# A change to a kernel

A Trainium2 kernel in Tile. Each change is traced through the code before it is run; then its result is given, and at the end why.

## The inputs

From the reference program:

~~~python
D_MODEL = 1024
BATCH = 1
SEQ = 256
DEPTH = 2
DEC_BATCH = 1
DEC_SEQ = 1024
PAST_LEN = 512
GRID_W = 64
HEAD_DIM = 64
BRANCH_W = 512
A_HEADS = BRANCH_W // HEAD_DIM
A_KV_HEADS = 2
A_KV_W = A_KV_HEADS * HEAD_DIM
A_WINDOW = 128
A_BLOCK = 128
B_HEADS = BRANCH_W // HEAD_DIM
NB_ROWS = 8
NB_COLS = 16
NB_QCOLS = 16
NB_KCOLS = 32
LRU_WIDTH = BRANCH_W
LRU_BLOCKS = 8
LRU_BW = LRU_WIDTH // LRU_BLOCKS
LRU_C = 8.0
CONV_W = 4
N_BRANCH = 3
Q_BLOCK = 128
ROPE_BASE = 10000.0
EPS = 1e-6
NEG_INF = -1e30
IN_SPLITS = (BRANCH_W, A_KV_W, A_KV_W, BRANCH_W,
             BRANCH_W, BRANCH_W, BRANCH_W, BRANCH_W,
             LRU_WIDTH, LRU_WIDTH,
             D_MODEL, D_MODEL, D_MODEL)
IN_COLS = sum(IN_SPLITS)
IN_OFFSETS = tuple(int(v) for v in np.cumsum(IN_SPLITS)[:-1])
kernel_name = "hybrid_diffusion_prefix_trunk_step"
~~~

The reference program's inputs, by name, type and shape:

~~~text
x_prompt: float32 [1, 256, 1024]
x_sample: float32 [1, 1024, 1024]
cache_ka: float32 [1, 2, 512, 2, 64]
cache_va: float32 [1, 2, 512, 2, 64]
cache_kb: float32 [1, 2, 512, 8, 64]
cache_vb: float32 [1, 2, 512, 8, 64]
state_lru: float32 [1, 2, 2, 512]
c: float32 [1, 1024]
c_ctx: float32 [1024]
norm_g: float32 [2, 1024]
w_ada: float32 [2, 1024, 3072]
b_ada: float32 [2, 3072]
w_in: float32 [2, 1024, 7424]
a_q_norm: float32 [2, 64]
a_k_norm: float32 [2, 64]
a_sink: float32 [2, 8]
b_q_norm: float32 [2, 64]
b_k_norm: float32 [2, 64]
b_rpb: float32 [2, 8, 15, 31]
lru_conv_w: float32 [2, 4, 512]
lru_conv_b: float32 [2, 512]
lru_wa: float32 [2, 2, 8, 64, 64]
lru_ba: float32 [2, 2, 512]
lru_wx: float32 [2, 2, 8, 64, 64]
lru_bx: float32 [2, 2, 512]
lru_lambda: float32 [2, 2, 512]
w_branch: float32 [2, 3, 512, 1024]
w_out: float32 [2, 1024, 1024]
~~~

## The kernel

This version passes the check below. Parts that the changes do not touch are left out, as marked.

~~~python
import heapq
from collections import deque
import numpy as np
import concourse.bass as bass
import concourse.tile as tile
from concourse import mybir
F32 = mybir.dt.float32
F32R = mybir.dt.float32r
AF = mybir.ActivationFunctionType
ALU = mybir.AluOpType
AX = mybir.AxisListType
P = 128
D = 1024
KD = D // P
NLAT = 1024
NCTX = 256
NTOK = NLAT + NCTX
NPAST = 512
DEPTH = 2
GRID_W = 64
ROWS = NLAT // GRID_W
HD = 64
CHUNKS = ((0, 512), (512, 512), (1024, 256))
EPS = 1e-6
NEG = -1e30
NKB = (NTOK + NPAST) // P
O_AQ, O_AK, O_AV, O_AG = 0, 512, 640, 768
O_BQ, O_BK, O_BV, O_BG = 1280, 1792, 2304, 2816
O_CX, O_CG = 3328, 3840
O_GATE = 4352
R_NG, R_BADA, R_CW, R_CB, R_BA, R_BX, R_LAM, R_ST, R_QN = 0, 8, 32, 48, 52, 60, 68, 76, 84
NROWS = 88
INS = ['x_prompt', 'x_sample', 'cache_ka', 'cache_va', 'cache_kb', 'cache_vb', 'state_lru', 'c', 'c_ctx',
# ... lines 34 to 37 left out
def shape_constants():
# ... lines 39 to 50 left out
    rs = np.clip(r - 4, 0, ROWS - 8)
    row_ok = (kr[None] >= rs[:, None]) & (kr[None] < rs[:, None] + 8)
    dc = 8 * dd[None] + kc[None] - c[:, None]
    col_ok = (dc >= -8) & (dc <= 7)
    mask_b = np.stack([np.where(row_ok & col_ok, 0.0, NEG), np.where(row_ok, 0.0, NEG)], axis=1)
    blk = np.kron(np.eye(2), np.ones((HD, HD))) / HD
    sel = np.zeros((P, 2))
    for j in range(4):
        sel[32 * j, 0] = sel[32 * j + 1, 1] = 1.0
    const = np.concatenate([np.eye(P), blk, np.ones((P, P)) / D, mask_a, sel], axis=1)
    return {"k_const": const.astype(np.float32), "k_rope": rope,
# ... lines 62 to 68 stand in the diff
        self.n = 0
        self.soon = []
        self.marks = {}
        self.need = deque()
        self.spare = deque()
        self.open = None
        self.ahead = None
        self.banks = ("d",)
        self.bank = 0
    def later(self, delay, fn):
        self.n += 1
        heapq.heappush(self.soon, (self.now + delay, self.n, fn))
    def next_bank(self):
        self.bank += 1
        return self.banks[self.bank % len(self.banks)]
    def settle(self):
        while self.soon:
            self.now = max(self.now, self.soon[0][0])
# ... lines 87 to 96 left out
        return next((fn for _, fn in q if hasattr(fn, "load")), None)
# ... lines 98 to 106 left out
    def fetch(self):
        for q in (self.need, self.spare):
            fn = self.loads(q)
            if fn is not None:
                t = q[0][0]()
                if t is not None and t <= self.now + 5000:
                    self.ahead = fn
                    fn.load()
                    return
# ... lines 116 to 129 left out
    def run(self, chains=(), drain=False):
# ... lines 131 to 133 left out
        while True:
# ... lines 135 to 145 left out
            if not chains and not self.need and self.open is None and not (drain and (self.spare or self.soon)):
# ... lines 147 to 149 left out
            if not chains and not self.need and self.open is None and not (drain and (self.spare or self.soon)):
                return
            t = [at(c) for c in chains] + [q[0][0]() for q in (self.need, self.spare) if q]
            t = [x for x in t if x is not None and x > self.now] + [x[0] for x in self.soon[:1]]
            assert t, "nothing can proceed"
            self.now = min(t)
def trunk(nc, tc, ctx, I, K, O):
    PSUM = bass.MemoryType.PSUM
    DRAM = bass.MemoryType.DRAM
    W = Weave()
    def pool(name, **kw):
        return tc.tile_pool(name=name, bufs=1, reuse_waits="tile", **kw)
    cp = ctx.enter_context(pool("const"))
    wp = ctx.enter_context(pool("weights"))
    dp = ctx.enter_context(tc.tile_pool(name="dram", bufs=1, space=DRAM))
    pp = ctx.enter_context(tc.tile_pool(name="psum", bufs=1, space=PSUM))
# ... lines 166 to 171 stand in the diff
        nc.tensor.matmul(out, a, b, start=start, stop=stop)
        n = 1
        for d in b.shape[1:]:
            n *= d
        W.now += max(n, 256) / 2.4 * (4 if a.dtype == F32 else 1) + 3
    def transpose(out, x, idn):
        nc.tensor.transpose(out, x, idn)
        W.now += 110
    def always():
        return 0.0
    def exp_ln(x):
        nc.scalar.add_instruction(mybir.InstLoadActFuncSet(
            name=nc.get_next_instruction_name(), engine=mybir.EngineType.Activation, act_func_set_id=EXP_LN,
            ins=[nc.scalar.lower_ap(x)], outs=[]))
    cst = cp.tile([P, 386], F32, name="cst")
# ... lines 187 to 189 left out
    fill = cp.tile([P, 2], F32, name="fill")
    nc.vector.memset(fill[:, 0:1], EPS)
    nc.vector.memset(fill[:, 1:2], 1e-37)
    eps_c, tiny_c = fill[:, 0:1], fill[:, 1:2]
    def dram(name):
        return dp.tile([P, NTOK], F32, name=name)
    x_d = [[dram(f"x_d{l}_{k}") for k in range(KD)] for l in range(DEPTH)]
    y_d = [[[dram(f"y_d{l}_{b}_{f}") for f in range(4)] for b in range(3)] for l in range(DEPTH)]
    g_d = [[[dram(f"g_d{l}_{b}_{f}") for f in range(KD)] for b in range(3)] for l in range(DEPTH)]
    s_d = [[[dram(f"s_d{l}_{b}_{f}") for f in range(4)] for b in range(3)] for l in range(DEPTH)]
    q_d = [[[dp.tile([HD, 2, 2, NTOK], F32, name=f"q_d{l}_{b}_{p}") for p in range(4)] for b in range(2)]
           for l in range(DEPTH)]
    k_d = [[[dp.tile([P, 2, NTOK + NPAST], F32, name=f"k_d{l}_{b}_{p}") for p in range(4 if b else 1)]
            for b in range(2)] for l in range(DEPTH)]
    v_d = [[[dp.tile([P, NTOK // P, 2, 2, HD], F32, name=f"v_d{l}_{b}_{p}") for p in range(4 if b else 1)]
            for b in range(2)] for l in range(DEPTH)]
# ... lines 206 to 212 stand in the diff
        q(rows[R_CW:R_CW + 16], I["lru_conv_w"][l].rearrange("j (f p) -> (j f) p", p=P))
        for r0, src in ((R_BA, I["lru_ba"]), (R_BX, I["lru_bx"]), (R_LAM, I["lru_lambda"])):
            q(rows[r0:r0 + 8], src[l].rearrange("d (f p) -> (d f) p", p=P))
        q(rows[R_ST:R_ST + 8], I["state_lru"][0, l].rearrange("d (f p) -> (d f) p", p=P))
        for i, nm in enumerate(("a_q_norm", "a_k_norm", "b_q_norm", "b_k_norm")):
            for h in range(2):
                q(rows[R_QN + i:R_QN + i + 1, h * HD:(h + 1) * HD], I[nm][l:l + 1])
        sk = cp.tile([P, 2, 8], F32, name=f"sink{l}")
        q(sk[:, 0], I["a_sink"][l:l + 1].to_broadcast([P, 8]))
        sink.append(sk)
        crows.append(rows)
    def derived(l):
        rows = crows[l]
        pt = ps_tile("t", f"colps{l}")
        transpose(pt[:, :NROWS], rows[:NROWS], ident[:NROWS, :NROWS])
        ct = cp.tile([P, NROWS], F32, name=f"colT{l}")
        nc.vector.tensor_copy(ct, pt[:, :NROWS])
# ... lines 230 to 237 stand in the diff
        nc.vector.tensor_scalar(dc[:, 12:20], ct[:, R_BX:R_BX + 8], 0.5, None, ALU.mult)
        lam = ct[:, R_LAM:R_LAM + 8]
        tmp = cp.tile([P, 40], F32, name=f"sp{l}", tag="sp")
        y, z, z2, acc, mx = (tmp[:, 8 * i:8 * i + 8] for i in range(5))
        nc.vector.tensor_scalar(mx, lam, -1.0, None, ALU.mult)
        nc.vector.tensor_tensor(y, lam, mx, ALU.min)
        nc.scalar.activation(y, y, AF.Exp)
        nc.vector.tensor_scalar(z, y, 2.0, None, ALU.add)
        nc.vector.reciprocal(z, z)
        nc.vector.tensor_tensor(z, z, y, ALU.mult)
        nc.vector.tensor_tensor(z2, z, z, ALU.mult)
        nc.vector.tensor_scalar(acc, z2, 1.0 / 17, 1.0 / 15, ALU.mult, ALU.add)
        for n in (13, 11, 9, 7, 5, 3, 1):
            nc.vector.tensor_tensor(acc, acc, z2, ALU.mult)
            nc.vector.tensor_scalar(acc, acc, 1.0 / n, None, ALU.add)
        nc.vector.tensor_tensor(acc, acc, z, ALU.mult)
        nc.vector.tensor_scalar(mx, mx, 0.0, None, ALU.max)
        nc.vector.scalar_tensor_tensor(acc, acc, 2.0, mx, ALU.mult, ALU.add)
        nc.vector.tensor_scalar(dc[:, 20:28], acc, -8.0, None, ALU.mult)
        nc.vector.tensor_scalar(dc[:, 28:36], acc, 8.0, None, ALU.mult)
    mod = [cp.tile([P, 24, 2], F32, name=f"mod{l}") for l in range(DEPTH)]
    sl = cp.tile([P, 16], F32, name="sl")
    def silu_cond(ap):
        rows = ap.tile([16, P], F32, tag="crow", name="crow")
        nc.scalar.dma_start(rows[0:8], I["c"][0].rearrange("(k p) -> k p", p=P))
        nc.scalar.dma_start(rows[8:16], I["c_ctx"].rearrange("(k p) -> k p", p=P))
        pt = ps_tile("t", "cps")
        transpose(pt[:, :16], rows, ident[:16, :16])
        cc = ap.tile([P, 16], F32, tag="ccol", name="ccol")
        nc.vector.tensor_copy(cc, pt[:, :16])
        nc.scalar.activation(sl, cc, AF.Exp, scale=-1.0)
        nc.vector.tensor_scalar(sl, sl, 1.0, None, ALU.add)
        nc.vector.reciprocal(sl, sl)
        nc.vector.tensor_tensor(sl, sl, cc, ALU.mult)
    def cond_columns(ap):
        sT = ap.tile([P, KD, 32], F32, tag="sT", name="sT")
# ... lines 274 to 297 stand in the diff
        b = colT[l][:, R_BADA + 4 * n:R_BADA + 4 * n + 4]
        nc.vector.tensor_tensor(mod[l][:, 4 * n:4 * n + 4], pt[:, 0:8].rearrange("p (f i) -> p f i", i=2),
                                b.unsqueeze(2).to_broadcast([P, 4, 2]), ALU.add)
        for f in range(4 * n, 4 * n + 4):
            if 8 <= f < 16:
# ... lines 303 to 316 stand in the diff
        return dcol[l][:, 52 + 2 * k + i:53 + 2 * k + i]
    def scol(l, k, i):
        return mod[l][:, k, i:i + 1]
    def load_w(w, c0, name):
# ... lines 321 to 330 stand in the diff
        nc.gpsimd.tensor_sub(lo, r, f32(hi))
        return [(hi[:, k], lo[:, k]) for k in range(4)]
    def split(hi, lo, x):
        nc.scalar.copy(hi, x)
        nc.vector.tensor_sub(lo, x, f32(hi))
    def product(ps, Wt, X):
        n = len(Wt)
        for k in range(n):
            (wh, wl), (xh, xl) = Wt[k], X[k]
            mm(ps, wh, xh, k == 0, False)
            mm(ps, wh, xl, False, False)
            mm(ps, wl, xh, False, k == n - 1)
            if k < n - 1:
                yield
    def job(w, c0, chunks, rhs, evac, name, before=None):
        Wt = []
        def load():
            if not Wt:
                Wt.extend(load_w(w, c0, f"w{name}"))
        def run():
            if before is not None:
                before()
            for ci in chunks:
                N = CHUNKS[ci][1]
                ps = ps_tile(W.next_bank(), f"{name}_{ci}")
                yield from product(ps[:, :N], Wt, rhs(ci))
                evac(ci, ps[:, :N])
                yield
        run.load = load
        return run
    def cols_of(H, ci, perm=False):
        c0, N = CHUNKS[ci]
        if not perm or c0 >= NLAT:
            return [(a[:, c0:c0 + N], b[:, c0:c0 + N]) for a, b in H]
        a0 = c0 // P
# ... lines 366 to 371 stand in the diff
        nc.scalar.activation(tmp, rs, AF.Square)
        nc.vector.scalar_tensor_tensor(tmp, ms, EPS, tmp, ALU.add, ALU.mult)
        nc.vector.tensor_scalar(tmp, tmp, -0.5, 1.5, ALU.mult, ALU.add)
        nc.vector.tensor_tensor(rs, rs, tmp, ALU.mult)
    def sum_squares(l, ci, xs, acc, add):
        N = CHUNKS[ci][1]
        for k in range(KD):
            dst = acc if k == 0 else cp.tile([P, 512], F32, tag="g2", name=f"nsq{l}_{ci}_{k}", bufs=3)
            nc.scalar.activation(dst[:, :N], xs[k][:, :N], AF.Square)
            if k:
                add(acc[:, :N], acc[:, :N], dst[:, :N])
    def token_rstd(l, ci, acc):
        N = CHUNKS[ci][1]
        ps = ps_tile("o", f"nps{l}_{ci}")
        mm(ps[:, :N], ones_d, acc[:, :N], True, True)
# ... lines 387 to 401 stand in the diff
            nc.scalar.activation(hh, t[:, :N], AF.Identity, bias=scol(l, k, cond))
            nc.vector.scalar_tensor_tensor(hl, t[:, :N], scol(l, k, cond), f32(hh), ALU.add, ALU.subtract)
        W.mark(("H", l, ci), 6000)
    def norm_chunk(l, ci, xs, H, sp):
        acc = sp.tile([P, 512], F32, tag="nacc", name=f"nacc{l}_{ci}")
        sum_squares(l, ci, xs, acc, nc.gpsimd.tensor_add)
        def finish():
            token_rstd(l, ci, acc)
            norm_apply(l, ci, xs, acc, H)
            W.mark(("x free", l - 1, ci))
        W.later(6000, finish)
    def h_tiles(hp, l):
        return [(hp.tile([P, NTOK], F32R, name=f"hh{l}_{k}", tag=f"hh{k}"),
                 hp.tile([P, NTOK], F32R, name=f"hl{l}_{k}", tag=f"hl{k}")) for k in range(KD)]
    def lru(l, H, rp):
        w_in = I["w_in"][l]
        dc, ct = dcol[l], colT[l]
        segs = ((0, 0, NLAT), (NLAT + 3, NLAT, NCTX))
        L = NTOK + 3
        tiles = {}
# ... lines 422 to 427 left out
        def cx_evac(f):
            def evac(ci, ps):
                c0, N = CHUNKS[ci]
                o = c0 + 2 if c0 < NLAT else c0 + 5
                nc.scalar.copy(tiles["cx", f][:, o:o + N], ps)
                if ci == 2:
                    W.mark(("cx", l, f), 1000)
# ... lines 435 to 439 left out
        def conv(f):
# ... lines 441 to 456 left out
            xh = rp.tile([P, L], F32R, tag="xh", name=f"xh{l}_{f}")
            xl = rp.tile([P, L], F32R, tag="xl", name=f"xl{l}_{f}")
# ... lines 459 to 461 left out
            tiles["at", f] = W.now + T["cv"]
        yield W.when(("cx", l, 0))
        conv(0)
        for f in range(4):
            yield tiles["at", f]
            gh, gl, xc, xh, xl = tiles[f]
            R = [rp.tile([P, NTOK], F32, tag="lR", name=f"lR{l}_{f}_{d}", bufs=3) for d in range(2)]
            J = [rp.tile([P, NTOK], F32, tag="lJ", name=f"lJ{l}_{f}_{d}", bufs=2) for d in range(2)]
            def gate(g, d, ci):
                c0, N = CHUNKS[ci]
                o = c0 if c0 < NLAT else c0 + 3
                ps = ps_tile("s", f"lg{l}_{f}_{d}_{g}_{ci}")
# ... lines 474 to 480 left out
            A, S = [], []
# ... lines 482 to 486 left out
            for d in range(2):
                nc.scalar.activation(R[d], R[d], AF.Ln, bias=1.0)
                nc.scalar.activation(R[d], R[d], AF.Exp, scale=-1.0)
                A.append(rp.tile([P, NTOK], F32, tag="lA", name=f"lA{l}_{f}_{d}", bufs=2))
                nc.scalar.activation(A[d], R[d], AF.Exp, scale=dc[:, 20 + 4 * d + f:21 + 4 * d + f])
                S.append(rp.tile([P, NTOK], F32, tag="lS", name=f"lS{l}_{f}_{d}", bufs=2))
# ... lines 493 to 504 left out
            exp_ln(S[0])
            for d in range(2):
                nc.scalar.activation(S[d], S[d], AF.Ln, bias=tiny_c, scale=0.25)
                nc.scalar.activation(S[d], S[d], AF.Exp, scale=0.5)
                for o, c0, N in segs:
                    nc.vector.scalar_tensor_tensor(J[d][:, c0:c0 + N], J[d][:, c0:c0 + N], 1.0, xc[:, o:o + N],
                                                   ALU.add, ALU.mult)
                nc.vector.tensor_tensor(S[d], S[d], J[d], ALU.mult)
                st = ct[:, R_ST + 4 * d + f:R_ST + 4 * d + f + 1]
                for o, c0, N in segs:
                    a, u, h = A[d][:, c0:c0 + N], S[d][:, c0:c0 + N], R[d][:, c0:c0 + N]
                    if d:
                        a, u, h = a[:, ::-1], u[:, ::-1], h[:, ::-1]
                    nc.vector.tensor_tensor_scan(h, a, u, st if c0 < NLAT else 0.0, ALU.mult, ALU.add)
                e = NTOK - 1 if d == 0 else NLAT
                dma(O[6][0, l, d, f * P:(f + 1) * P].rearrange("(p o) -> p o", o=1), R[d][:, e:e + 1])
            nc.vector.tensor_add(R[0], R[0], R[1])
# ... lines 522 to 534 stand in the diff
               for b in range(3) for f in range(KD)]
        out += [((lambda chunks=(0, 1, 2), b=b, f=f, o=o: gate_job(l, H, o + f * P, s_d[l][b][f],
                                                                   f"sg{l}_{b}_{f}{chunks[0]}", b == 1, chunks)))
                for b, o in ((2, O_CG), (1, O_BG), (0, O_AG)) for f in range(4)]
        return out
    def attention(l, H, ap):
        w_in = I["w_in"][l]
        loaded = []
        def qk_norm(ps, N, gain, rope_c0, name, then):
            raw = ap.tile([P, 512], F32, tag="qraw", name=f"{name}_raw", bufs=2)
            sq = ap.tile([P, 512], F32, tag="qsq", name=f"{name}_sq", bufs=2)
            nc.scalar.activation(sq[:, :N], ps, AF.Square)
            nc.vector.tensor_scalar(raw[:, :N], ps, gain, None, ALU.mult)
# ... lines 548 to 562 stand in the diff
                    dma(cs, K["k_rope"][:, :, rope_c0:rope_c0 + N])
                    nc.vector.stream_shuffle(rs, raw, [(i + 16) % 32 for i in range(32)])
                    nc.gpsimd.tensor_tensor(rs, rs, cs[:, 1], ALU.mult)
                    nc.gpsimd.tensor_tensor(raw, raw, cs[:, 0], ALU.mult)
                    nc.gpsimd.tensor_add(raw, raw, rs)
                then(raw[:, :N])
            W.later(T["ms"], finish)
        def to_dram(x, N, name, put, psum=False):
# ... lines 571 to 582 left out
        def k_jobs(br, p, cond):
            name = f"{br}{l}_{p}"
            perm, rope = br == 1, br == 0
            c0w = O_BK + p * P if br else O_AK
            h0 = 2 * p if br else 0
            out = O[4] if br else O[2]
            def start():
                t = ap.tile([P, 4, P], F32, tag="qraw", name=f"kc{name}", bufs=2)
                src = I["cache_kb"] if br else I["cache_ka"]
                dma(t, src[0, l, :, h0:h0 + 2].rearrange("(j p) h d -> p j (h d)", p=P))
                def cached():
                    pt = ps_tile("t", f"kct{name}")
# ... lines 595 to 598 left out
            def evac(ci, ps):
                c0, N = CHUNKS[ci]
                def then(kn):
                    if c0 >= NLAT:
                        def to_tokens():
                            pt = ps_tile("t", f"kt{name}")
                            for j in range(2):
                                transpose(pt[:, j * P:(j + 1) * P], kn[:, j * P:(j + 1) * P], ident)
                            ko = ap.tile([P, 2, P], F32, tag="Y", name=f"ko{name}", bufs=2)
                            nc.scalar.copy(ko, pt[:, :2 * P].rearrange("p (j m) -> p j m", j=2))
                            dma(out[0, l, :, h0:h0 + 2].rearrange("(j p) h d -> p j (h d)", p=P), ko)
                        W.later(T["tok"], to_tokens)
                    to_dram(kn, N, f"k{name}_{ci}", k_put(br, p, c0, N))
                    W.mark(("K", br, l, p, ci), 4000)
                qk_norm(ps, N, dcol[l][:, 2 * br + 1:2 * br + 2], c0 if rope and c0 < NLAT else None,
                        f"k{name}_{ci}", then)
            W.need.append((cond, job(w_in, c0w, (0, 1, 2), lambda ci: cols_of(H, ci, perm), evac, f"k{name}", start)))
        def v_jobs(br, p, cond):
            name = f"{br}{l}_{p}"
            perm = br == 1
            c0w = O_BV + p * P if br else O_AV
            h0 = 2 * p if br else 0
            out = O[5] if br else O[3]
            def evac(ci, ps):
                c0, N = CHUNKS[ci]
                vr = ap.tile([P, 512], F32, tag="qraw", name=f"vr{name}_{ci}", bufs=2)
                nc.scalar.copy(vr[:, :N], ps)
                def finish():
                    pt = ps_tile("t", f"vt{name}_{ci}")
                    nb = N // P
                    for j in range(nb):
                        transpose(pt[:, j * P:(j + 1) * P], vr[:, j * P:(j + 1) * P], ident)
                    src = pt[:, :N].rearrange("p (j h d) -> p j h d", j=nb, h=2)
                    st = ap.tile([P, 4, 2, 2, HD], F32R, tag="stage", name=f"vs{name}_{ci}", bufs=2)
                    split(st[:, :nb, :, 0], st[:, :nb, :, 1], src)
                    dma(v_d[l][br][p][:, c0 // P:c0 // P + nb], f32(st[:, :nb]))
                    if c0 >= NLAT:
                        vo = ap.tile([P, 2, P], F32, tag="Y", name=f"vo{name}", bufs=2)
                        nc.scalar.copy(vo, pt[:, :2 * P].rearrange("p (j m) -> p j m", j=2))
                        dma(out[0, l, :, h0:h0 + 2].rearrange("(j p) h d -> p j (h d)", p=P), vo)
                    W.mark(("V", br, l, p, ci), 4000)
                W.later(T["v"], finish)
            W.need.append((cond, job(w_in, c0w, (0, 1, 2), lambda ci: cols_of(H, ci, perm), evac, f"v{name}")))
        def q_jobs(br, p, cond):
            name = f"{br}{l}_{p}"
            perm, rope = br == 1, br == 0
            c0w = (O_BQ if br else O_AQ) + p * P
            def evac(ci, ps):
                c0, N = CHUNKS[ci]
                def put(h, part):
                    dma(q_d[l][br][p][:, h, :, c0:c0 + N], part)
                def then(qn):
                    to_dram(qn, N, f"q{name}_{ci}", put)
                    W.mark(("Q", br, l, p, ci), 4000)
                qk_norm(ps, N, dcol[l][:, 2 * br:2 * br + 1], c0 if rope and c0 < NLAT else None,
                        f"q{name}_{ci}", then)
            W.need.append((cond, job(w_in, c0w, (0, 1, 2), lambda ci: cols_of(H, ci, perm), evac, f"q{name}")))
        class Keys:
# ... lines 657 to 661 left out
            def load_k(c):
                src = k_d[l][c.br][c.p]
# ... lines 664 to 668 left out
            def load_v(c):
                h0 = 2 * c.p if c.br else 0
                t = ap.tile([P, 4, 2, HD], F32, tag="qraw", name=f"vc{c.name}", bufs=2)
                src = I["cache_vb"] if c.br else I["cache_va"]
# ... lines 673 to 688 left out
                t = ap.tile([P, 2, 384], F32, tag="bias", name=f"bias{c.name}_{x}", bufs=2)
# ... lines 690 to 695 left out
        class Group:
# ... lines 697 to 705 left out
            def blocks(g, t):
# ... lines 707 to 717 left out
            def score(g, s, i):
# ... lines 719 to 729 left out
                pt = ap.tile([P, 7 * P], F32, tag="Pr", name=f"P{g.name}_{u}", bufs=2 * BEHIND + 2)
# ... lines 731 to 745 left out
                else:
                    m0 = P if tt == 0 else 0
# ... lines 748 to 797 left out
            def finish(g):
# ... lines 799 to 805 left out
                Y = ap.tile([P, 256], F32, tag="Y", name=f"Y{g.name}", bufs=2)
# ... lines 807 to 825 left out
        def chain(groups):
            o_free = [0.0]
            after = {g: h.keys for g, h in zip(groups, groups[1:])}
            def step(i, s, prev):
                cur = groups[i] if i < len(groups) else None
                t0 = 0.0
                if cur is not None:
                    cur.score(s, 0)
                    t0 = W.now + T["t0"]
                scored = cur is None
                if prev is not None:
# ... lines 837 to 841 left out
                    for j, bank in enumerate(bk):
                        yield h.soft[r]
                        pq = h.to_keys(r, j, bank, kbs)
                        tb = W.now + T["tb"]
# ... lines 846 to 875 left out
            first = groups[0].keys
# ... lines 877 to 911 left out
        before = []
# ... lines 913 to 925 left out
    def merge_jobs(l, mp, zpool, rest, swap):
        Y, Z, acc, gated, gate = {}, [], [], {}, {}
# ... lines 928 to 959 left out
        def evac(b, k):
            def run(ci, ps):
                c0, N = CHUNKS[ci]
                g = gate[b, k][:, c0:c0 + N]
                z = acc[k][:, c0:c0 + N]
                if b == 2:
                    nc.vector.scalar_tensor_tensor(z, g, 1.0, ps, ALU.add, ALU.mult)
                else:
                    nc.vector.scalar_tensor_tensor(g, g, 1.0, ps, ALU.add, ALU.mult)
                    nc.gpsimd.tensor_add(z, z, g)
                if b == 0:
                    split(Z[k][0][:, c0:c0 + N], Z[k][1][:, c0:c0 + N], z)
                    if ci == 2:
                        W.mark(("Z", l, k), 3000)
            return run
        def start(b, k):
            load_gate(b, k)
            if b == 2:
                acc.append(mp.tile([P, NTOK], F32, tag="acc", name=f"acc{l}_{k}") if k == KD - 1 else
                           zpool().tile([P, NTOK], F32, tag="z", name=f"acc{l}_{k}", bufs=2 * KD))
            if b == 0:
                Z.append(tuple(zpool().tile([P, NTOK], F32R, tag="z", name=f"z{l}_{k}_{i}", bufs=2 * KD)
# ... lines 982 to 995 left out
    def output_jobs(l, ci, Z, xp, then):
        c0, N = CHUNKS[ci]
        cond = 0 if c0 < NLAT else 1
        xs = []
        def evac(k):
            def run(_, ps):
                xt = xp.tile([P, 512], F32, tag="x", name=f"xo{l}_{ci}_{k}", bufs=8)
                dma(xt[:, :N], x_d[l][k][:, c0:c0 + N])
                nc.vector.scalar_tensor_tensor(xt[:, :N], ps, gcol(l, k, cond), xt[:, :N], ALU.mult, ALU.add)
                if l + 1 < DEPTH:
                    dma(x_d[l + 1][k][:, c0:c0 + N], xt[:, :N])
                xs.append(xt)
                if k == KD - 1:
                    then(xs)
            return run
# ... lines 1011 to 1013 left out
    def write_out(ci, xs):
        c0, N = CHUNKS[ci]
        def block(j, h):
            def run():
                pt = ps_tile("t", f"yo{ci}_{j}_{h}")
                for k in range(4):
                    transpose(pt[:, k * P:(k + 1) * P], xs[4 * h + k][:, j * P:(j + 1) * P], ident)
                t = cp.tile([P, 512], F32, tag="g2", name=f"yot{ci}_{j}_{h}", bufs=3)
                nc.scalar.copy(t, pt)
                dst = O[1][0, c0 + j * P:c0 + (j + 1) * P] if c0 < NLAT else O[0][0, j * P:(j + 1) * P]
                dma(dst[:, h * 512:(h + 1) * 512], t)
                if j == N // P - 1 and h == 1:
                    W.mark(("x free", DEPTH - 1, ci))
            return run
        for j in range(N // P):
            for h in range(2):
                W.later(1500 + 700 * (2 * j + h), block(j, h))
    def input_load(ci, sp):
        c0, N = CHUNKS[ci]
# ... lines 1033 to 1053 stand in the diff
        t_d = dp.tile([8, 16, 3, 31 * 8], F32, name="t_d")
        z = cp.tile([16, 248], F32, tag="g2", name="bz", bufs=3)
        nc.vector.memset(z, 0.0)
# ... lines 1057 to 1074 stand in the diff
    with tc.manual_schedule(engines={mybir.EngineType.PE}):
        sides = ("left", "right")
        hcm = pool("h0", side=sides[0])
        H = h_tiles(hcm.__enter__(), 0)
        W.banks = ("d", "t")
        jobs = gate_jobs(0, H)
        with pool("start", side=sides[1]) as sp:
            tk = input_load(0, sp)
# ... lines 1083 to 1118 stand in the diff
            W.banks = ("d",)
            with pool(f"att{l}", side=there) as ap:
                W.run([attention(l, H, ap)])
                W.settle()
            W.banks = ("d", "s", "t")
            with pool(f"m{l}", side=there) as mp:
                zcm = pool(f"z{l}", side=here)
                def swap():
                    hcm.__exit__(None, None, None)
                    M["z"] = zcm.__enter__()
                    yield
                M = {}
                merge, Z = merge_jobs(l, mp, lambda: M["z"], [j() for j in jobs[-3:]], swap)
                W.spare.extend(merge)
                W.run(drain=True)
            if l + 1 < DEPTH:
                hcm = pool(f"h{l + 1}", side=there)
                H = h_tiles(hcm.__enter__(), l + 1)
                jobs = gate_jobs(l + 1, H)
# ... lines 1138 to 1158 left out
def kernel(**inputs):
# ... lines 1160 to 1162 left out
    ins = {k: np.ascontiguousarray(inputs[k]) for k in INS}
# ... lines 1164 to 1169 left out
~~~

## The check

Each version is built for the chip and then run in the instruction-level simulator with its race detector on. The run must end, and the outputs must be finite and agree with the reference within bounds. A version can fail by a data race, a semaphore race, a deadlock, NaN or inf, wrong values, a read of memory that it has not written, or a refusal by the build. The simulator fills memory that was never written with NaN and refuses most reads of bytes that still belong to an earlier tile. Tile gives a tile its slot at its first write; tiles of one tag take their slots in the order in which the code first writes them, while other ready work may be reordered; a deadlock over slots is found when the kernel is built.

## Change 1, to the kernel above

~~~diff
--- before.py
+++ after.py
@@ -62,7 +62,7 @@
             "k_maskb": mask_b.astype(np.float32)}
 EXP_LN = 6
 BEHIND = 2
-T = dict(ms=1800, v=1500, tok=3000, scale=1000, t0=2600, tb=2000, o=2000, soft=7000, pace=9000, lg=600, lr=8000, cv=9500, le=4000)
+T = dict(aa=2, ab=3, ap=1600, ac=2500, ms=1800, v=1500, tok=3000, scale=1000, t0=2600, tb=2000, o=2000, soft=7000, pace=9000, lg=600, lr=8000, cv=9500, le=4000)
 class Weave:
     def __init__(self):
         self.now = 0.0
@@ -166,6 +166,9 @@
     def ps_tile(tag, name):
         return pp.tile([P, 512], F32, tag=tag, name=name, bufs={"d": 2, "s": 3, "t": 2, "o": 1}[tag])
     dma = nc.sync.dma_start
+    def ordered(ins):
+        return tc.keep_in_program_order(ins) if starting else ins
+    starting = [True]
     def f32(ap):
         return ap.bitcast(F32)
     def mm(out, a, b, start, stop):
@@ -206,7 +209,7 @@
     bias_d = [dp.tile([P, 8, 3, P], F32, name=f"bias_d{l}") for l in range(DEPTH)]
     colT, dcol, sink, crows = [], [], [], []
     def columns(l, ap):
-        q = nc.scalar.dma_start
+        q = nc.gpsimd.dma_start
         rows = ap.tile([P, P], F32, tag="rows", name=f"rows{l}")
         for r0, n, src in ((R_NG, 8, I["norm_g"][l]), (R_BADA, 24, I["b_ada"][l]), (R_CB, 4, I["lru_conv_b"][l])):
             q(rows[r0:r0 + n], src.rearrange("(k p) -> k p", p=P))
@@ -230,8 +233,9 @@
         colT.append(ct)
         dc = cp.tile([P, 68], F32, name=f"dcol{l}")
         dcol.append(dc)
-        sk = sink[l]
-        nc.vector.tensor_scalar(sk[:, 1], sk[:, 0], -1.0, None, ALU.mult)
+    def constants(l):
+        sk, ct, dc = sink[l], colT[l], dcol[l]
+        tc.keep_in_program_order(nc.vector.tensor_scalar(sk[:, 1], sk[:, 0], -1.0, None, ALU.mult))
         for i, c in enumerate((HD ** -0.5, 1.0, HD ** -0.5, 1.0)):
             nc.vector.tensor_scalar(dc[:, i:i + 1], ct[:, R_QN + i:R_QN + i + 1], -0.5 * c, None, ALU.mult)
         nc.vector.tensor_scalar(dc[:, 4:12], ct[:, R_BA:R_BA + 8], -1.0, None, ALU.mult)
@@ -274,24 +278,20 @@
         nc.vector.memset(sT, 0.0)
         nc.vector.tensor_copy(sT[:, :, 0:2], sl.rearrange("p (i k) -> p k i", i=2))
         return sT
-    def ada_chunk(l, n, ap, sT, bufs, tag, pause):
-        ps = ps_tile(tag, f"ada{l}_{n}")
-        ahead = []
-        for i in range(KD + bufs - 2):
-            if i < KD:
-                w = ap.tile([P, 512], F32, tag="wa", name=f"wa{l}_{n}_{i}", bufs=bufs)
-                dma(w, I["w_ada"][l, i * P:(i + 1) * P, n * 512:(n + 1) * 512])
-                ahead.append(w)
-            k = i - bufs + 2
-            if k >= 0:
-                j = k % 4
-                nc.tensor.matmul(ps[32 * j:32 * j + 32], sT[:, k], ahead.pop(0), start=k < 4, stop=k >= 4)
-                W.now += 300
-            yield W.now + pause
-        m4 = ap.tile([P, 512], F32, tag="wa", name=f"m4{l}_{n}", bufs=bufs)
-        nc.vector.tensor_copy(m4, ps)
-        yield W.now + 2500
-        pt = ps_tile("t", f"adat{l}_{n}")
+    def ada_load(l, n, i, kk, ap, bufs, q=dma):
+        w = ap.tile([P, kk, 512], F32, tag="wa", name=f"wa{l}_{n}_{i}", bufs=bufs)
+        src = I["w_ada"][l, i * kk * P:(i + 1) * kk * P, n * 512:(n + 1) * 512]
+        return w, q(w, src.rearrange("(k p) m -> p k m", p=P))
+    def ada_product(ps, sT, k, w):
+        j = k % 4
+        nc.tensor.matmul(ps[32 * j:32 * j + 32], sT[:, k], w, start=k < 4, stop=k >= 4)
+        W.now += 300
+    def ada_parts(l, n, ps, ap, copy):
+        m4 = ap.tile([P, 512], F32, tag="m4", name=f"m4{l}_{n}", bufs=2)
+        copy(m4, ps)
+        return m4
+    def ada_columns(l, n, m4, tag):
+        pt = ps_tile(tag, f"adat{l}_{n}")
         for f in range(4):
             nc.tensor.matmul(pt[:, 2 * f:2 * f + 2], m4[:, f * P:(f + 1) * P], sel, start=True, stop=True)
         W.now += 900
@@ -303,14 +303,27 @@
                 k = f - 8
                 nc.vector.tensor_scalar(dcol[l][:, 36 + 2 * k:38 + 2 * k], mod[l][:, f], 1.0,
                                         colT[l][:, R_NG + k:R_NG + k + 1], ALU.add, ALU.mult)
-            elif f >= 16:
-                k = f - 16
-                nc.vector.tensor_scalar(dcol[l][:, 52 + 2 * k:54 + 2 * k], mod[l][:, f], 0.5, None, ALU.mult)
+        if n >= 4:
+            f = 4 * n
+            nc.vector.tensor_scalar(dcol[l][:, 52 + 2 * (f - 16):60 + 2 * (f - 16)],
+                                    mod[l][:, f:f + 4].rearrange("p f i -> p (f i)"), 0.5, None, ALU.mult)
+    def ada_chunk(l, n, ap, sT):
+        ps = ps_tile("o", f"ada{l}_{n}")
+        ahead = []
+        for i in range(KD + T["aa"]):
+            if i < KD:
+                ahead.append(ada_load(l, n, i, 1, ap, T["ab"], nc.gpsimd.dma_start)[0])
+            if i >= T["aa"]:
+                ada_product(ps, sT, i - T["aa"], ahead.pop(0)[:, 0])
+            yield W.now + T["ap"]
+        m4 = ada_parts(l, n, ps, ap, nc.vector.tensor_copy)
+        yield W.now + T["ac"]
+        ada_columns(l, n, m4, "t")
     def ada_chain(chunks, ap):
         yield W.now + 15000
         sT = cond_columns(ap) if chunks else None
         for l, n in chunks:
-            yield from ada_chunk(l, n, ap, sT, 3, "o", 2000)
+            yield from ada_chunk(l, n, ap, sT)
     def hcol(l, k, i):
         return dcol[l][:, 36 + 2 * k + i:37 + 2 * k + i]
     def gcol(l, k, i):
@@ -321,10 +334,10 @@
         parts = []
         for k0 in range(0, w.shape[0] // P, 4):
             r = wp.tile([P, 4, P], F32, tag="wr", name=f"{name}_r{k0}", bufs=2)
-            dma(r, w[k0 * P:(k0 + 4) * P, c0:c0 + P].rearrange("(k p) m -> p k m", p=P))
+            ordered(dma(r, w[k0 * P:(k0 + 4) * P, c0:c0 + P].rearrange("(k p) m -> p k m", p=P)))
             parts += split_w(r, f"{name}_{k0}")
         return parts
-    def split_w(r, name):
+    def split_w(r, name, wp=wp):
         hi = wp.tile([P, 4, P], F32R, tag="wh", name=f"{name}_h", bufs=4)
         lo = wp.tile([P, 4, P], F32R, tag="wl", name=f"{name}_l", bufs=4)
         nc.scalar.copy(hi, r)
@@ -366,6 +379,29 @@
         def v(t):
             return t[:, 0:NLAT].rearrange("p (r a c) -> p a r c", r=ROWS, a=8)[:, a0:a0 + 4]
         return [(v(a), v(b)) for a, b in H]
+    def wide(w, blocks, ci, rhs, sp):
+        c0, N = CHUNKS[ci]
+        ps = [ps_tile(W.next_bank(), f"{name}_{ci}") for _, _, name in blocks]
+        for k0 in (0, 4):
+            Wt = []
+            for c, _, name in blocks:
+                r = sp.tile([P, 4, P], F32, tag="ww", name=f"w{name}_r{k0}", bufs=4)
+                ordered(dma(r, w[k0 * P:(k0 + 4) * P, c:c + P].rearrange("(k p) m -> p k m", p=P)))
+                Wt.append(split_w(r, f"w{name}_{k0}", sp if k0 else wp))
+                yield
+            for k in range(4):
+                xh, xl = rhs[k0 + k]
+                for p, Wj in zip(ps, Wt):
+                    wh, wl = Wj[k]
+                    mm(p[:, :N], wh, xh[:, c0:c0 + N], k0 + k == 0, False)
+                    mm(p[:, :N], wh, xl[:, c0:c0 + N], False, False)
+                    mm(p[:, :N], wl, xh[:, c0:c0 + N], False, k0 + k == KD - 1)
+                if k < 3:
+                    yield
+            if k0:
+                for p, (_, evac, _) in zip(ps, blocks):
+                    evac(ci, p[:, :N])
+            yield
     def rstd(rs, ms, tmp):
         nc.scalar.activation(rs, ms, AF.Ln, bias=eps_c)
         nc.scalar.activation(rs, rs, AF.Exp, scale=-0.5)
@@ -387,15 +423,10 @@
         exp_ln(ps[:, :N])
         tmp = cp.tile([P, 512], F32, tag="g2", name=f"nw{l}_{ci}", bufs=3)
         rstd(acc[:, :N], ps[:, :N], tmp[:, :N])
-    def norm_stats(l, ci, xs, sp):
-        acc = sp.tile([P, 512], F32, tag="nacc", name=f"nacc{l}_{ci}", bufs=2)
-        sum_squares(l, ci, xs, acc, nc.vector.tensor_add)
-        token_rstd(l, ci, acc)
-        return acc
-    def norm_apply(l, ci, xs, rs, H):
+    def norm_apply(l, ci, xs, rs, H, ks=range(KD)):
         c0, N = CHUNKS[ci]
         cond = 0 if c0 < NLAT else 1
-        for k in range(KD):
+        for k in ks:
             t = cp.tile([P, 512], F32, tag="g2", name=f"nt{l}_{ci}_{k}", bufs=3)
             nc.vector.scalar_tensor_tensor(t[:, :N], xs[k][:, :N], hcol(l, k, cond), rs[:, :N], ALU.mult, ALU.mult)
             hh, hl = H[k][0][:, c0:c0 + N], H[k][1][:, c0:c0 + N]
@@ -522,13 +553,15 @@
             dma(y_d[l][2][f], R[0])
             W.mark(("lru", l, f))
             yield W.now + T["le"]
-    def gate_job(l, H, c0w, dst, name, perm=False, chunks=(0, 1, 2)):
+    def gate_evac(dst, name):
         def evac(ci, ps):
             c0, N = CHUNKS[ci]
             t = cp.tile([P, 512], F32, tag="g2", name=f"t{name}_{ci}", bufs=3)
             nc.scalar.copy(t[:, :N], ps)
             dma(dst[:, c0:c0 + N], t[:, :N])
-        return job(I["w_in"][l], c0w, chunks, lambda ci: cols_of(H, ci, perm), evac, name)
+        return evac
+    def gate_job(l, H, c0w, dst, name, perm=False, chunks=(0, 1, 2)):
+        return job(I["w_in"][l], c0w, chunks, lambda ci: cols_of(H, ci, perm), gate_evac(dst, name), name)
     def gate_jobs(l, H):
         out = [((lambda chunks=(0, 1, 2), b=b, f=f: gate_job(l, H, O_GATE + b * D + f * P, g_d[l][b][f],
                                                              f"gt{l}_{b}_{f}{chunks[0]}", chunks=chunks)))
@@ -548,15 +581,17 @@
             def finish():
                 ms = ps_tile("t", f"{name}_ms")
                 mm(ms[:, :N], blk, sq[:, :N], True, True)
+                me = cp.tile([P, 512], F32, tag="g2", name=f"{name}_me", bufs=3)
+                nc.vector.tensor_scalar(me[:, :N], ms[:, :N], EPS, None, ALU.add)
                 if not loaded:
-                    exp_ln(ms[:, :N])
+                    exp_ln(me[:, :N])
                     loaded.append(True)
                 rs = sq
-                nc.scalar.activation(rs[:, :N], ms[:, :N], AF.Ln, bias=eps_c)
+                nc.scalar.activation(rs[:, :N], me[:, :N], AF.Ln)
                 nc.scalar.activation(rs[:, :N], rs[:, :N], AF.Exp, scale=-0.5)
                 nc.vector.tensor_tensor(raw[:, :N], raw[:, :N], rs[:, :N], ALU.mult)
                 nc.scalar.activation(rs[:, :N], rs[:, :N], AF.Square)
-                nc.vector.scalar_tensor_tensor(rs[:, :N], ms[:, :N], EPS, rs[:, :N], ALU.add, ALU.mult)
+                nc.vector.tensor_tensor(rs[:, :N], me[:, :N], rs[:, :N], ALU.mult)
                 nc.vector.scalar_tensor_tensor(raw[:, :N], rs[:, :N], -3.0, raw[:, :N], ALU.add, ALU.mult)
                 if rope_c0 is not None:
                     cs = ap.tile([P, 2, 512], F32, tag="stage", name=f"{name}_cs", bufs=2)
@@ -1033,21 +1068,29 @@
         tk = []
         for j in range(N // P):
             t = sp.tile([P, D], F32, tag="xtok", name=f"xtok{ci}_{j}", bufs=4)
-            dma(t, I["x_sample"][0, c0 + j * P:c0 + (j + 1) * P] if c0 < NLAT else I["x_prompt"][0, j * P:(j + 1) * P])
+            ordered(dma(t, I["x_sample"][0, c0 + j * P:c0 + (j + 1) * P] if c0 < NLAT else I["x_prompt"][0, j * P:(j + 1) * P]))
             tk.append(t)
         return tk
     def input_chunk(ci, tk, sp):
         c0, N = CHUNKS[ci]
         xs = []
         for k in range(KD):
-            xt = sp.tile([P, 512], F32, tag="x", name=f"xi{ci}_{k}", bufs=16)
+            if c0 < NLAT:
+                xt = sp.tile([P, 512], F32, tag="x", name=f"xi{ci}_{k}", bufs=12)
+            else:
+                if k % 4 == 0:
+                    four = sp.tile([P, 2, 512], F32, tag="wa", name=f"xi{ci}_{k}", bufs=6)
+                xt = four[:, k % 4 // 2, k % 2 * 256:k % 2 * 256 + 256]
             pt = ps_tile("s", f"xt{ci}_{k}")
             for j, t in enumerate(tk):
                 transpose(pt[:, j * P:(j + 1) * P], t[:, k * P:(k + 1) * P], ident)
-            nc.vector.tensor_copy(xt[:, :N], pt[:, :N])
-            dma(x_d[0][k][:, c0:c0 + N], xt[:, :N])
+            (nc.scalar.copy if k % 2 else nc.vector.tensor_copy)(xt[:, :N], pt[:, :N])
             xs.append(xt)
         return xs
+    def keep(ci, xs):
+        c0, N = CHUNKS[ci]
+        for k in range(KD):
+            ordered(dma(x_d[0][k][:, c0:c0 + N], xs[k][:, :N]))
     def bias_tables():
         q = dma
         rp_d = dp.tile([16, 31, 31], F32, name="rp_d")
@@ -1057,18 +1100,18 @@
         q(rp_d[:, 0:8], z.rearrange("p (a b) -> p a b", a=8))
         q(rp_d[:, 23:31], z.rearrange("p (a b) -> p a b", a=8))
         q(rp_d[:, 8:23], I["b_rpb"].rearrange("l h a b -> (l h) a b"))
-        def shift():
-            for c in range(8):
-                for d in range(3):
-                    j0 = 8 * d + 7 - c
-                    q(t_d[c, :, d].rearrange("h (i k) -> h i k", k=8), rp_d[:, :, j0:j0 + 8])
-        def rows(l):
+        def shift(c, d):
+            j0 = 8 * d + 7 - c
+            q(t_d[c, :, d].rearrange("h (i k) -> h i k", k=8), rp_d[:, :, j0:j0 + 8])
+        def rows(l, r):
+            i0 = (15 - r) * 8
+            q(bias_d[l][8 * r:8 * r + 8], t_d[:, 8 * l:8 * l + 8, :, i0:i0 + P])
+        for c in range(8):
+            for d in range(3):
+                W.later(20000 + 3000 * (3 * c + d), lambda c=c, d=d: shift(c, d))
+        for l in range(DEPTH):
             for r in range(ROWS):
-                i0 = (15 - r) * 8
-                q(bias_d[l][8 * r:8 * r + 8], t_d[:, 8 * l:8 * l + 8, :, i0:i0 + P])
-        W.later(10000, shift)
-        for l in range(DEPTH):
-            W.later(30000 + 20000 * l, lambda l=l: rows(l))
+                W.later(100000 + 100000 * l + 3000 * r, lambda l=l, r=r: rows(l, r))
     def fill(n):
         for _ in range(n):
             W.dense()
@@ -1083,36 +1126,84 @@
             silu_cond(sp)
             sT = cond_columns(sp)
             columns(0, sp)
-            xs = input_chunk(0, tk, sp)
-            adas = [ada_chunk(0, n, sp, sT, 9, "d", 0) for n in range(4)]
-            for _ in range(KD):
-                next(adas[0])
+            first = wide(I["w_in"][0], [(O_GATE + f * P, gate_evac(g_d[0][0][f], f"tgt0_0_{f}w"), f"gt0_0_{f}w")
+                                        for f in range(4)], 0, H, sp)
+            wa = {}
+            def load_ada(n):
+                wa[n] = []
+                for i in range(4):
+                    w, ins = ada_load(0, n, i, 2, sp, 6)
+                    ordered(ins)
+                    wa[n].append(w)
+            def ada_products(n):
+                ps = ps_tile("s", f"ada0_{n}")
+                for k in range(KD):
+                    ada_product(ps, sT, k, wa[n][k // 2][:, k % 2])
+                return ada_parts(0, n, ps, sp, nc.scalar.copy)
+            load_ada(0)
+            next(first)
+            next(first)
+            load_ada(2)
+            next(first)
+            next(first)
+            load_ada(1)
+            load_ada(3)
+            xs = [input_chunk(0, tk, sp)]
+            acc = [sp.tile([P, 512], F32, tag="nacc", name=f"nacc0_{ci}", bufs=2) for ci in range(2)]
+            sum_squares(0, 0, xs[0], acc[0], nc.vector.tensor_add)
+            m0 = ada_products(0)
             derived(0)
-            for _ in adas[0]:
-                pass
-            rs = norm_stats(0, 0, xs, sp)
-            for n in (1, 2, 3):
-                for _ in adas[n]:
-                    pass
-            norm_apply(0, 0, xs, rs, H)
-            W.spare.extend((always, j((0,))) for j in jobs[:3])
-            for ci in (1, 2):
-                xs = input_chunk(ci, input_load(ci, sp), sp)
-                rs = norm_stats(0, ci, xs, sp)
-                fill(8)
-                norm_apply(0, ci, xs, rs, H)
-            fill(8)
+            ada_columns(0, 0, m0, "o")
+            token_rstd(0, 0, acc[0])
+            m2 = ada_products(2)
+            ada_columns(0, 2, m2, "o")
+            norm_apply(0, 0, xs[0], acc[0], H, range(4))
+            m1 = ada_products(1)
+            next(first)
+            next(first)
+            m3 = ada_products(3)
+            next(first)
+            ada_columns(0, 1, m1, "o")
+            ada_columns(0, 3, m3, "o")
+            next(first)
+            norm_apply(0, 0, xs[0], acc[0], H, range(4, 8))
+            for _ in range(4):
+                next(first)
+            tk = input_load(1, sp)
+            W.spare.extend((always, j((0,))) for j in jobs[4:8])
+            W.fetch()
+            keep(0, xs[0])
+            next(first)
+            next(first)
+            xs.append(input_chunk(1, tk, sp))
+            tk = input_load(2, sp)
+            sum_squares(0, 1, xs[1], acc[1], nc.vector.tensor_add)
+            for _ in range(2):
+                next(first)
+            xs.append(input_chunk(2, tk, sp))
+            acc.append(sp.tile([P, 512], F32, tag="nacc", name="nacc0_2", bufs=2))
+            sum_squares(0, 2, xs[2], acc[2], nc.vector.tensor_add)
+            fill(9)
+            token_rstd(0, 1, acc[1])
+            token_rstd(0, 2, acc[2])
+            norm_apply(0, 1, xs[1], acc[1], H)
+            keep(1, xs[1])
+            norm_apply(0, 2, xs[2], acc[2], H)
+            fill(9)
+            starting.clear()
+            keep(2, xs[2])
+            constants(0)
+            fill(9)
             bias_tables()
-        W.spare.clear()
-        W.spare.extend((always, j((1, 2))) for j in jobs[:3])
+        W.spare.extend((always, j((1, 2))) for j in jobs[:8])
         for l in range(DEPTH):
             here, there = sides[l % 2], sides[1 - l % 2]
-            jobs = jobs[3:] if l == 0 else jobs[1:]
+            jobs = jobs[8:] if l == 0 else jobs[1:]
             W.spare.extend((always, j()) for j in jobs[:-3])
             with pool(f"lru{l}", side=there) as rp:
                 if l == 0:
                     columns(1, rp)
-                    W.later(20000, lambda: derived(1))
+                    W.later(30000, lambda: (derived(1), constants(1)))
                 late = [(0, 4), (0, 5)] + [(1, n) for n in range(6)] if l == 0 else []
                 W.run([lru(l, H, rp), ada_chain(late, rp)])
                 W.settle()
~~~

### Trace

1. Inventory, in diff order.
- `T` gains `aa, ab, ap, ac`.
- `ordered`/`starting` wrap some sync DMAs in `tc.keep_in_program_order`.
- `columns` moves its loads to the gpsimd queue.
- `derived` is cut in two; the second half becomes `constants`.
- `ada_chunk` becomes `ada_load`, `ada_product`, `ada_parts`, `ada_columns`: tag `wa` is now `[P,kk,512]`, tag `m4` is new with 2 slots, and the PSUM tags are `s`, `o`, `t`.
- `split_w` takes a pool.
- `wide` is new: four PSUM accumulators, tag `ww`, and `wh`/`wl` in `sp`.
- `norm_apply` takes `ks`; `gate_evac` is factored out.
- `qk_norm` gets an SBUF tile `me` on tag `g2`.
- `input_chunk` uses 12 `x` slots, and `wa` slots for chunk 2; `keep` writes `x_d`.
- The `bias_tables` copies are spread over time.
- The start sequence is rewritten, 8 jobs are pulled forward, and `derived(1)` moves to 30000.

2. Does the `wide` generator run out? Per `k0` there are 4 yields for loads, 3 from `if k < 3`, and one at the end: 8, so 16 in all. The `next(first)` calls are 2+2, then 2, 1, 1 (total 8), then 4 (12), 2 (14), 2 (16). The 16th resumes after k=6, runs k=7 and the evacuations, and stops at the final yield. There is no StopIteration, and the last products are emitted.

3. Are the H columns ready? Calls 5 to 8 multiply k=0..3. `norm_apply(..., range(4))` precedes them; it reads `mod[:,0..3]` from chunk n=0 and `dcol` 36..43 from n=2 (f=8..11). Both `ada_columns(0, 0, ...)` and `ada_columns(0, 2, ...)` come before it. `range(4, 8)` needs n=1 and n=3, both emitted just before. `colT[0]` and `dcol[0]` come from `derived(0)`, ahead of the first `ada_columns`.

4. PSUM while `wide` is open. `W.banks = ("d", "t")` alternates, so four accumulators take both `d` and both `t` slots, at their first write in call 5. `derived(0)` uses `t`, but before call 5. Between calls 5 and 16 the other users are `ada_products` (`s`), `ada_columns` (`o`) and `input_chunk` (`s`). The first `fill(9)` follows call 16. So nothing asks for a held slot. Each accumulator has its own bank, so the `start` of one clears no other group's bits; the Trainium skill's PSUM page makes the clear per bank and quadrant.

5. `ada_product` with `start=k < 4`: output rows `32*j`, j=k%4. Trips k=0..3 each start one quadrant, k=4..7 add to it. Different quadrants of a bank are independent by the same page. `ada_parts` reads the bank after the last product.

6. `wa` slots: 16 loads, then two `four` tiles, over 6 slots. Load order is n=0 (slots 0-3), n=2 (4, 5, 0, 1), n=1 (2, 3, 4, 5), n=3 (0-3). Products run 0, 2, 1, 3. So n=2's third tile waits for m0, n=1's third for m2, n=3's third for m1: always an earlier product. The sync DMAs are chained, so could a blocked load hold something m0 needs? m0 needs `sT`, n=0's tiles and an `s` bank, whose earlier users need `xtok0`; all are queued before the blocked load. The `ww` loads behind it serve only call 5 onwards. Splits of late `ww` tiles on ScalarE precede the odd `nc.scalar.copy` of `input_chunk` in the code, but ready copies may pass unready splits; only PE is under `manual_schedule`.

7. `x` slots: 8 + 8 over 12. xi1_4..7 need xi0_0..3 free. Their readers are the squares, `norm_apply(0, 0)` and `keep(0, xs[0])`, all emitted earlier. `input_load(1)` before `keep` waits, for its `xtok` slots, only for chunk 0 transposes. `input_load(2)` follows and waits for chunk 1's. No cycle.

8. Chunk 2 view: `four[:, k % 4 // 2, k % 2 * 256: ...+256]` gives k=0 (0,0), 1 (0,256), 2 (1,0), 3 (1,256); four disjoint 256-wide pieces, N=256. `nacc0_2` takes the slot of `acc[0]`, last read by `norm_apply(0, 0, ..., range(4, 8))`, emitted earlier.

9. Space in the start pool, since it is near full. `sp`: xtok 16384, x 24576, wa 24576, ww 8192, wh and wl 16384, nacc 4096, m4 4096, crow 512, ccol 64, sT 1024, rows 512: 100416. H: 16×5120 = 81920. `wp`: 20480. `cp`: cst 1568 padded, fill 32, colT 704, dcol 576, sink 128, mod 384, sl 64, sp 160, g2 6144: 9760. Sum 212576 against about 212,800. It fits by about 200 bytes on the printed tiles; lines 187 to 189 are left out. The lru pool grows by 4096 for `m4`; its total cannot be formed.

10. Gate coverage for l=0, b=0: `wide` gives f=0..3 chunk 0, `jobs[4:8]` gives f=4..7 chunk 0, `jobs[:8]` with `(1, 2)` gives the rest, and `jobs[8:]` follows. Four chunk-0 jobs take 9 steps each (8 yields and the end), 36. If `W.dense` takes one step per call, 27 are run in the three fills. Do the others vanish? `W.spare.clear()` is removed, so they stay queued, and H remains live. The `dense` body is left out.

11. `wh` in `wp`: four for k0=0, read until call 8. `W.fetch()` loads a job after call 12, so its four reuse released slots. The second half uses `sp`.

12. `colT[1]` is a Python list entry made at 30000. The chain waits 15000, then each chunk yields 10×1600 + 2500 = 18500; (1,0) reaches `ada_columns` near 70500, past 30000. `constants(0)` precedes `lru(0)`; `constants(1)` follows `derived(1)` in one lambda. In `ada_chunk`, loads lead by 2 with 3 slots.

13. `bias_tables`: shifts run from 20000 to 89000, rows from 100000 and 200000. Are they emitted before attention reads `bias_d`? `W.settle()` after the lru run pops all of `soon` first, shifts before rows.

14. `me` is `ms + EPS`; Ln without bias and the product with the square are the old values. `ms` is its only PSUM input. `me` lives within one `finish`, so three `g2` slots suffice. In `ada_columns`, n=4 fills `dcol` 52..59 and n=5 fills 60..67, in the old order.

15. Weighing: no fault follows from the printed lines. The riskiest new access is `wa` recycled through chained DMAs, closed by the product order 0, 2, 1, 3 with n=0 loaded first. The remaining risks are the margin of about 200 bytes and the unseen `keep_in_program_order` and `dense`. The forecast is a pass.

Verdict before the run: it passes the check (chance of passing: 76 in 100).

### Result

The version passed the check.

## Why change 1 passed

A near version deadlocked:

~~~text
DeadlockException: Deadlock detected!
Tile xi1_4_685 (needed by I-691, InstTensorCopy from kernel.py::1080) is waiting for a slot of tag 'x' of pool 'start' (bufs=12); all of that tag's slots are held by xi0_0_350, xi0_1_357, xi0_2_364, xi0_3_371, xi0_4_378, xi0_5_385, xi0_6_392, xi0_7_399, xi1_0_657, xi1_1_664, xi1_2_671, xi1_3_678.
Tile xt1_7_707 (needed by I-708, InstMatmult from kernel.py::181) is waiting for a slot of tag 's' of pool 'psum' (bufs=3); all of that tag's slots are held by xt1_4_686, xt1_5_693, xt1_6_700.
If the tiles on a line above must be live at the same time, raise bufs= for their tag or give some of them another tag.
  line 1247, in kernel: build(nc, ins, consts)
[cut]
~~~

From that version to this one (the hunks that bear on the fault; 6 others are left out):

~~~diff
--- before.py
+++ after.py
@@ -1074,5 +1076,10 @@
         xs = []
         for k in range(KD):
-            xt = sp.tile([P, 512], F32, tag="x", name=f"xi{ci}_{k}", bufs=12)
+            if c0 < NLAT:
+                xt = sp.tile([P, 512], F32, tag="x", name=f"xi{ci}_{k}", bufs=12)
+            else:
+                if k % 4 == 0:
+                    four = sp.tile([P, 2, 512], F32, tag="wa", name=f"xi{ci}_{k}", bufs=6)
+                xt = four[:, k % 4 // 2, k % 2 * 256:k % 2 * 256 + 256]
             pt = ps_tile("s", f"xt{ci}_{k}")
             for j, t in enumerate(tk):
@@ -1164,27 +1171,29 @@
                 next(first)
             tk = input_load(1, sp)
+            W.spare.extend((always, j((0,))) for j in jobs[4:8])
+            W.fetch()
+            keep(0, xs[0])
             next(first)
             next(first)
-            W.spare.extend((always, j((0,))) for j in jobs[4:8])
-            for ci in (1, 2):
-                xs.append(input_chunk(ci, tk, sp))
-                if ci == 2:
-                    acc.append(sp.tile([P, 512], F32, tag="nacc", name=f"nacc0_{ci}", bufs=2))
-                if ci == 1:
-                    for _ in range(2):
-                        next(first)
-                    tk = input_load(2, sp)
-                sum_squares(0, ci, xs[ci], acc[ci], nc.vector.tensor_add)
-                fill(9)
-                token_rstd(0, ci, acc[ci])
-                norm_apply(0, ci, xs[ci], acc[ci], H)
-                keep(ci - 1, xs[ci - 1])
+            xs.append(input_chunk(1, tk, sp))
+            tk = input_load(2, sp)
+            sum_squares(0, 1, xs[1], acc[1], nc.vector.tensor_add)
+            for _ in range(2):
+                next(first)
+            xs.append(input_chunk(2, tk, sp))
+            acc.append(sp.tile([P, 512], F32, tag="nacc", name="nacc0_2", bufs=2))
+            sum_squares(0, 2, xs[2], acc[2], nc.vector.tensor_add)
+            fill(9)
+            token_rstd(0, 1, acc[1])
+            token_rstd(0, 2, acc[2])
+            norm_apply(0, 1, xs[1], acc[1], H)
+            keep(1, xs[1])
+            norm_apply(0, 2, xs[2], acc[2], H)
+            fill(9)
             starting.clear()
-            fill(9)
             keep(2, xs[2])
             constants(0)
             fill(9)
             bias_tables()
-        W.spare.clear()
         W.spare.extend((always, j((1, 2))) for j in jobs[:8])
         for l in range(DEPTH):
~~~

The weakest place is the release of the 12 `x` slots. Chunks 0 and 1 take 16 tiles, so `xi1_4` to `xi1_7` reuse the slots of `xi0_0` to `xi0_3`. Those slots free only after their last readers, among them the store in `keep(0, xs[0])`. That store and the `xtok` loads both go through `ordered`, so they keep program order.

Here `keep(0, xs[0])` stands before `input_chunk(1, tk, sp)` and `input_load(2, sp)`. It waits for chunk 0 data and, in the chain, for earlier loads such as `input_load(1, sp)` and those of `W.fetch()`, none of which waits for a chunk 1 transpose.

In the near version `keep(ci - 1, xs[ci - 1])` came after `input_load(2, sp)`. The message shows `xi1_4` blocked by the 12 held slots, and `xt1_7` blocked by the three `s` banks. The likely rest of the cycle is that the chunk 2 token loads need the `xtok` slots of chunk 1, whose transposes wait for those banks, while the store sat behind the loads.

Chunk 2 also leaves `x` for `wa`. With 24 tiles on `x`, `xi2_4` would need `xi1_0`, whose `keep(1, xs[1])` still comes later (not run).

The rule is from the code and message: no ordered load may precede the store it indirectly needs. The old kernel had 16 `x` slots and unordered stores inside `input_chunk`.

On a chip. No chip run of this version is shown, and a pass in the simulator leaves that open.

The trace in hindsight. Step 7 decided it: it lists `keep(0, xs[0])` among the readers "emitted earlier" and places `input_load(2)` after it. It does not name the fixed PE order. Step 15 ranks the `wa` reuse as riskiest, while the near run broke on `x`.

Step 11 is false in "its four reuse released slots", said of `wh`: one fetched job writes two `wh` tiles (and two `wl`), one per `k0`. The conclusion stands.

The space sum recounts to 212576, about 200 under a limit of about 212,800. Steps 9 and 10 lean on left-out lines (187 to 189, `dense`). The pass settles, for the build and simulator, the space and the unseen `keep_in_program_order`.

To carry over. When stores and loads are chained in program order and a tag's slots are cut, check that the store releasing each reused slot precedes every chained load that waits, through PSUM banks or other tags, on the new tile.
